# A change to a kernel

A Trainium2 kernel in raw Bass. Each change is traced through the code before it is run; then its result is given, and at the end why.

## The inputs

From the reference program:

~~~python
D_MODEL = 1024
BATCH = 1
SEQ = 512
DEPTH = 2
CONV_WIDTH = 512
CONV_KSIZE = 3
ATTN_HEADS = 8
HEAD_DIM = 64
ATTN_WIDTH = ATTN_HEADS * HEAD_DIM
IDX_HEADS = 8
IDX_DIM = 64
INDEX_TOPK = 256
Q_BLOCK = 128
ROPE_THETA = 10000.0
POOL_WINDOWS = (2, 4, 8, 16)
POOL_GROUPS = 4
POOL_WIDTH = 512
POOL_GROUP_DIM = POOL_WIDTH // POOL_GROUPS
N_BRANCHES = 3
RMS_EPS = 1e-6
IN_SPLITS = (CONV_WIDTH, CONV_WIDTH, CONV_WIDTH, CONV_WIDTH,
             ATTN_WIDTH, ATTN_WIDTH, ATTN_WIDTH, ATTN_WIDTH,
             IDX_HEADS * IDX_DIM, IDX_DIM, IDX_HEADS,
             POOL_WIDTH, POOL_WIDTH,
             N_BRANCHES * D_MODEL)
IN_WIDTH = 4 * CONV_WIDTH + 4 * ATTN_WIDTH + IDX_HEADS * IDX_DIM + IDX_DIM + IDX_HEADS + 2 * POOL_WIDTH + N_BRANCHES * D_MODEL
GRID_W = 64
ATT_Q_HEADS = 8
ATT_KV_HEADS = 2
ATT_Q_W = ATT_Q_HEADS * HEAD_DIM
ATT_KV_W = ATT_KV_HEADS * HEAD_DIM
HY_WIDTH = 512
HY_ORDER = 2
HY_BANDS = 16
HY_EMB = 1 + 2 * HY_BANDS
HY_FFN = 64
def setup_inputs(seed=0):
    out = dict(first_inputs(seed))
    for name, value in second_inputs(seed + 1).items():
        if name != "x":
            out[name + "_2"] = value
    return out
def setup_inputs(seed=0):
    import zlib
    import numpy as np
    out = dict(_drawn_inputs(seed))
    spreads = {}
    factors = {'q_norm_g': 4.753,
     'k_norm_g': 5.339,
     'ln_mix_2': 3.471,
     'attn_qnorm_2': 8.0,
     'attn_knorm_2': 8.0,
     'hy_b1_2': 8.0,
     'hy_b2_2': 6.286,
     'hy_b3_2': 5.17,
     'hy_freq_2': 8.0,
     'gla_b_lr_2': 3.3,
     'gla_onorm_2': 7.817,
     'ln_x_2': 8.0,
     'ln_mem_2': 8.0,
     'x_qnorm_2': 8.0,
     'x_knorm_2': 8.0,
     'ln_mlp_2': 5.617}
    for name, (base, spread) in spreads.items():
        noise = np.random.default_rng([zlib.crc32(name.encode()), seed]).standard_normal(out[name].shape)
        drawn = base * np.exp(spread * noise) if base else spread * noise
        out[name] = __import__('jax').numpy.asarray(drawn.astype(out[name].dtype))
    for name, factor in factors.items():
        out[name] = (out[name] * factor).astype(out[name].dtype)
    return out
~~~

## The kernel

This version passes the check below. Parts that the changes do not touch are left out, as marked.

~~~python
import numpy as np
import concourse.bass as bass
from concourse import mybir
from contextlib import ExitStack
SEQ = 512
CUT = 512
DM = 1024
EPS = 1e-6
NEG = -1e30
GONE = -3e38
BIG = 3e38
MAGIC = 12582912.0
# ... lines 13 to 32 left out
        self.sem, self.n, self.at = sem, 0, {}
    def up(self, *tags):
        self.n += 1
        for t in tags:
            self.at[t] = (self.sem, self.n)
        return self.sem, 1
class Landing:
    def __init__(self, sems):
        self.sems, self.n, self.at = sems, 0, {}
    def up(self, tag):
        i = self.n % len(self.sems)
        self.at[tag] = (self.sems[i], 16 * (self.n // len(self.sems) + 1))
        self.n += 1
        return self.sems[i], 16
# ... lines 47 to 51 left out
    def wait_ge(self, sig, tag):
        if tag in sig.at:
            self.value(*sig.at[tag])
        else:
            sig.at[tag] = (None, 0)
# ... lines 57 to 66 left out
class Unit:
    def __init__(self, kind, *a, src=None, w=(), pj=False, s=False, t=False, o=False):
        self.kind, self.a, self.src, self.w = kind, a, src, list(w)
        self.pj, self.s, self.t, self.o = pj, s, t, o
        self.w0 = None
def vector_splits(u):
    return False
def pe_time(u):
    k, n = u.kind, len(u.w)
    if k in ("vtok", "gvtok", "xv", "xk"):
        return 2.8 if k[0] == "x" else 5.5
    if k == "by":
        return 2.8
    if k == "inv":
        return 3.5
    if k in ("fspec", "uspec"):
        return 3.4
    if n:
# ... lines 85 to 91 stand in the diff
    if k == "ikw":
        return [(("ik", a[0]), 1.2)]
    if k == "iwrope":
        return [(("ik", a[0]), 4.0)]
    if k == "iqrope":
        return [(("iq", *a), 3.8)]
    if k == "idx":
        l, c, i = a
        return [(("iqrope", l, c), 3.2), (("iwrope", l), 3.8), (("idx", l, c, i - 1) if i > 1 else ("idx", l, c - 1, 3), 1.5)]
    if k == "vtok" and a[1] == 0:
        return [(("idx", a[0], 3, 3), 1.8), (("rt", a[0]), 0.5)]
    if k == "sel":
        l, i, r = a
        return [(("sel", l, i, r - 1) if r else ("sel", l, i - 1, 16), 2.4 + 0.2 * i), (("idx", l, 3, 3), 3.0)]
    if k == "k" and a[0] == "b":
        return [(("ysplit", a[1], 1, 1), 4.0)]
    if k == "gate" and a[0] == "b" and a[2] == 1:
        return [(("ysplit", a[1], 1, 1), 4.0)]
# ... lines 110 to 129 left out
    if k == "pv":
        return [(("tr", *a, 3), 1.4), (("atty", *a[1:2], a[2] - 1) if a[0] == "a" else ("bsplit", a[1], a[2] - 1), 1.6)]
    if k == "atty":
        return [(("pv", "a", *a), 0.6), (("agate", *a), 2.0)]
    if k == "bsplit":
        return [(("inv", a[0], 1, 3), 0.0), (("pv", "b", *a), 0.6), (("pbc", *a), 0.9)]
    if k == "by":
        ab, l, br, c = a[:4]
        return [(("split", ("YA", "YB", "YC")[br], (ab, l), 3), 2.0)]
    if k == "pp":
        return [(("pu", *a), 1.0 + 1.7 * (a[1] + 1))]
    if k == "pmix":
        return [(("pp", *a), 5.0)]
    if k == "gscan":
        return [(("gfront", *a, 1), 6.5)]
    if k == "gexp":
        return [(("gscan", a[0], a[1]), 5.0)]
    if k == "gmul":
        return [(("gexp", *a), 3.2), (("gq", a[0], a[1]), 1.2)]
    if k == "gturn":
        return [(("gmul", *a, 1), 3.0)]
    if k == "gstate":
# ... lines 152 to 162 stand in the diff
        l, hp, hh = a
        return [(("gnorm", l, hp), 3.0 + 0.7 * hh), (("go", *a), 1.8)]
    if k == "mnorm":
        return [(("msq", a[0]), 5.0)]
    if k == "msplit":
        return [(("mnorm", a[0]), 2.8 + 1.6 * a[1])]
    if k == "xkss":
        return [(("xk", *a, 1), 1.8)]
    if k == "xk":
        return [(("msplit", a[0], 3), 2.6)]
    if k == "xq":
        return [(("xsc", a[0], a[1] - 2), 0.0)]
    if k == "xqss":
        return [(("xq", *a, 1), 2.8)]
    if k == "xsc":
        l, hd = a
        return [(("xqss", l, hd), 0.5), (("xsc", l, hd - 1), 6.0)]
    if k == "xnrm":
        return [(("xsc", *a), 5.0)]
    if k == "xtr":
        return [(("xnrm", *a), 2.0)]
    if k == "xpv":
        return [(("xtr", a[0], a[1]), 1.4)]
# ... lines 186 to 266 left out
def order_of_work(steps):
# ... lines 268 to 298 left out
    def block_one(l):
        n = l
        H = ("H", n)
        A = ("a", l)
# ... lines 303 to 317 left out
        main = [proj("iq", l, 0, src=H, w=[(*A, "iq", 0)]), Unit("ikw", l, t=True), Unit("iwrope", l)]
        for c in range(4):
            if c < 3:
                main.append(proj("iq", l, c + 1, src=H, w=[(*A, "iq", c + 1)]))
            main.append(Unit("iqrope", l, c))
            main += [Unit("idx", l, c, i, s=True) for i in (1, 2, 3)]
        main += [Unit("rt", n, pj=True)]
        main += [Unit("vtok", l, j, src=H, w=[(*A, "v", j)], s=(j == 0), t=(j == 0)) for j in range(4)]
# ... lines 326 to 330 left out
        main += qk(0)
        for c in range(4):
            nxt = qk(c + 1) if c < 3 else []
            for i in range(4):
                main.append(Unit("sc", "a", l, c, i, s=True))
                main += nxt[:2]
                nxt = nxt[2:]
                if i:
                    main.append(Unit("tr", "a", l, c, i - 1, t=True))
                main.append(Unit("nrm", "a", l, c, i))
            main += nxt
            main.append(proj("agate", l, c, src=H, w=[(*A, "agate", c)]))
            main.append(Unit("tr", "a", l, c, 3, t=True))
            main.append(Unit("pv", "a", l, c, o=True))
            main += [Unit("atty", l, c), Unit("split", "YB", A, c)]
        out = after_norm(n, first) + merged(main, sel, side, picks=PICKS["one"])
# ... lines 347 to 354 left out
    def mix_second(l):
        x = 2 + 3 * l
        H = ("H", x)
        B = ("b", l)
# ... lines 359 to 377 left out
        for o, f in enumerate((f0, f1)):
# ... lines 379 to 388 left out
                Unit("kss", "b", l, 0, pj=True), Unit("vturn", l, t=True), Unit("kbc", "b", l, 0, pj=True),
                Unit("krope", "b", l, 0)] + qc(0)
        main = head
        for c in range(4):
            nxt = qc(c + 1) if c < 3 else []
            for i in range(4):
                main.append(Unit("sc", "b", l, c, i, s=True))
                main += nxt[:1]
                nxt = nxt[1:]
                if i:
                    main.append(Unit("tr", "b", l, c, i - 1, t=True))
            main += [Unit("tr", "b", l, c, 3, t=True), Unit("pbc", l, c, pj=True), Unit("pv", "b", l, c, o=True), Unit("bsplit", l, c)]
        out += merged(tokens, filters, parts, main, gates, gated("b", l, x, 1, ("YB", B), True, False), picks=PICKS["hyena"])
        main = [Unit("rt", x, pj=True), proj("lr", l, src=H, w=[(*B, "lr", 0)])]
        main += [Unit("gfront", l, 0, d, pj=True) for d in range(2)]
        main += [Unit("gscan", l, 0)]
        main += [Unit("gvtok", l, j, src=H, w=[(*B, "gv", j)], s=(j == 0), t=(j == 0)) for j in range(4)]
        for hp in range(2):
# ... lines 407 to 414 stand in the diff
            main += [Unit("gout", l, hp, s=True, o=True), Unit("gnorm", l, hp)]
            main += [proj("go", l, hp, hh, src=H, w=[(*B, "go", 2 * hp + hh)]) for hh in range(2)]
            for hh in range(2):
                main += [Unit("gback", l, hp, hh, pj=True), Unit("split", "YC", B, 2 * hp + hh)]
        out += merged(main, gated("b", l, x, 0, ("YA", B), False, False), picks=PICKS["gla"])
        last = [Unit("gld", l)]
        for c in range(8):
            last.append(proj("by", "b", l, 2, c, False, True, src=("YC", B), w=[(*B, "br", 2, c)]))
            if c:
                last.append(Unit("split", "M", B, c - 1))
        last += [Unit("split", "M", B, 7)] + out_product(x, "wo", l, "b", ("M", B))
        return out + merged(memory(l), last, picks=PICKS["memory"])
    def memory(l):
        B = ("b", l)
        out = [Unit("mld", l), Unit("msq", l), Unit("mnorm", l, pj=True)] + [Unit("msplit", l, j) for j in range(4)]
        for hd in range(4):
            out += [Unit("xk", l, hd, kk, src=("MN", l), w=[(*B, "xk", 2 * hd + kk)], pj=True) for kk in range(2)]
            out += [Unit("xkss", l, hd, pj=True)]
        for half in range(2):
            out += [Unit("xv", l, half, j, src=("MN", l), w=[(*B, "xv", half, j)], t=(j == 0)) for j in range(4)]
        return out
    def cross(l):
        x = 3 + 3 * l
        H = ("H", x)
        B = ("b", l)
        def xq(hd):
            return [proj("xq", l, hd, kk, src=H, w=[(*B, "xq", 2 * hd + kk)]) for kk in range(2)] + [
                Unit("xqss", l, hd, pj=True)]
# ... lines 443 to 448 left out
        sc = [Unit("xsc", l, hd, s=True) for hd in range(4)]
        nrm = [Unit("xnrm", l, hd) for hd in range(4)]
        tr = [Unit("xtr", l, hd, t=True) for hd in range(4)]
        projections = [q[hd][kk] for hd in range(4) for kk in range(2)]
        sums = [q[hd][2] for hd in range(4)]
# ... lines 454 to 456 left out
    def mlp(l, aux):
        x = 4 + 3 * l
        H = ("H", x)
        out = []
        for half in range(2):
# ... lines 462 to 504 left out
def program(nc, ins, place, out, steps=8):
    ctx = ExitStack()
    with ctx:
        def fixed(name, shape, dt=fp32):
            return ctx.enter_context(nc.sbuf_tensor(name, shape, dt))
        H = fixed("H", [128, 8, 2, 512], fp32r)
        WRAW = fixed("WRAW", [128, NRAW, 1024])
        WSP = fixed("WSP", [128, NSP, 2, 1024], fp32r)
        RN = fixed("RN", [128, 512])
        ACC = fixed("ACC", [128, 512])
        def at(first, name, n, dt=fp32):
# ... lines 516 to 528 left out
        FS = at(32, "FS0", 8), at(24, "FS1", 8)
        SKB, FACC, HYT, W3 = (at(48, "SK0", 1), at(64, "SK1", 1)), at(49, "FACC", 2), at(51, "HYT", 2), at(53, "W3", 2)
        HID, WIN, FT = at(55, "HID", 1), at(56, "WIN", 2), at(58, "FT", 4)
        US, TS = (at(53, "US0", 4), at(61, "US1", 4)), at(57, "TS", 4)
        FMT = at(50, "FMT", 5)
        YBC, YAB, MB = at(0, "YBC", 8, fp32r), at(8, "YAB", 8, fp32r), at(24, "MB", 16, fp32r)
        MBG = at(24, "MBG", 16)
        MSB = at(16, "MSB", 8)
        COSB, SINB, KB, VB, QB = at(24, "COSB", 1), at(25, "SINB", 1), at(26, "KB", 2), at(28, "VB", 1), at(29, "QB", 2)
        VF, RXB, PB, PTB, GB = at(35, "VF", 1), at(31, "RXB", 4), at(36, "PB", 4), at(40, "PTB", 8), at(61, "GB", 3)
        WL, LR, RST, GV = at(64, "WL", 1), at(25, "LR", 1), at(26, "RST", 1), at(27, "GV", 4)
        LG, ES, GKQ = at(31, "LG", 4), at(35, "ES", 4), at(39, "GKQ", 2)
        KI, QD, AM, SS = at(41, "KI", 2), at(43, "QD", 2), at(45, "AM", 4), at(49, "SS", 4)
        GS = at(53, "GS", 4)
        MN, MT, KM, VM = at(8, "MN", 8, fp32r), at(57, "MT", 4), at(49, "KM", 4), at(53, "VM", 4)
        MACC, KSQ = at(46, "MACC", 1), at(44, "KSQ", 2)
        YX, XQ, XSQ, XP, XPT = at(8, "YX", 16, fp32r), at(24, "XQ", 4), at(28, "XSQ", 4), at(32, "XP", 8), at(40, "XPT", 4)
        YM, XN, MR = at(0, "YM", 32, fp32r), at(32, "XN", 8), at(40, "MR", 4)
# ... lines 547 to 553 stand in the diff
        IW = fixed("IW", [128, 32])
        banks = [ctx.enter_context(nc.psum_tensor(f"B{i}", [128, 512], fp32)) for i in range(8)]
        S0, S1, T0, T1, O = 3, 4, 5, 6, 7
# ... lines 557 to 563 stand in the diff
        mm_done = Signal(sem("s_mm_done"))
        act_done = Signal(sem("s_act_done"))
        dve_done = Signal(sem("s_dve_done"))
        pool_done = Signal(sem("s_pool_done"))
        hi_done = Signal(sem("s_hi_done"))
        lo_done = Signal(sem("s_lo_done"))
        raw_in = [Landing([sem(f"s_raw{i}")]) for i in range(NRAW)]
        landed = Landing([sem(f"s_landed{i}") for i in range(40)])
        s_out = sem("s_out")
        signals = [mm_done, act_done, dve_done, pool_done, hi_done, lo_done, landed] + raw_in
        plan = order_of_work(steps)
        weights = [k for u in plan for k in u.w]
        NW = len(weights)
        def par(name, i=0, rows=128):
            c = place["par", name] + i
            return PAR[0:rows, c:c + 1]
        def rope_number(ab, what, c):
            if ab == "a":
# ... lines 582 to 668 left out
        for u in plan:
            if u.pj:
                bank_of[(u.kind, *u.a)] = (u.pj - 1) % 3
                pj_engine[u.pj] = u.kind in ("cgate", "pgate", "q", "k", "qss", "kss", "agate", "gate", "facmm", "go", "xq", "xqss", "xk", "xkss", "mnorm", "park", "tokv",
# ... lines 673 to 689 left out
        def index_bank(c, i, hh):
            return ((S0, S1), (T1, O))[(3 * c + i - 1) % 2][hh]
# ... lines 692 to 695 left out
        def token_slice(i):
            return slice((0, 2, 1, 3)[i], 512, 4)
        def tensor(e):
            w = Waits(e)
            drained = {}
            def take(b, sig, tag):
                if b in drained:
                    w.wait_ge(*drained[b])
                drained[b] = (sig, tag)
                return banks[b]
            def take_pj(u):
                return take((u.pj - 1) % 3, act_done if pj_engine[u.pj] else dve_done, ("pj", u.pj))
# ... lines 708 to 711 left out
            def project(u):
                b = take_pj(u) if u.pj else take(merge_bank(u.a[0], u.a[3]), dve_done, ("lo", "M", u.a[0:2], u.a[3]))
# ... lines 714 to 716 left out
                for g in range(len(u.w)):
# ... lines 718 to 720 left out
                    for k in range(kn):
                        rh, rl, tag = src[k0 + k]
                        w.wait_ge(dve_done, tag)
                        if n == 256:
                            cut = slice(256 * (k % 2), 256 * (k % 2) + 256)
# ... lines 726 to 732 left out
            def by_token(u, j, bs, ntok, cut):
# ... lines 734 to 736 left out
                for tq in range(ntok):
                    for kk in range(2):
# ... lines 739 to 741 left out
                        sl = slice(cut * kk + 128 * tq, cut * kk + 128 * tq + 128)
                        R = [x[:, 4 * kk:4 * kk + 4, :].rearrange("p a c -> p (a c)") for x in (hi, lo)]
                        x = mm3(banks[bs[tq]][:, :], (lh[:, sl], ll[:, sl]), R, k == 0, k == 7)
# ... lines 745 to 749 left out
            w.wait_ge(landed, "cst")
            for u in plan:
# ... lines 752 to 754 left out
                elif k in ("vtok", "gvtok"):
                    if a[1] == 0:
                        for i, b in enumerate((S0, S1, T0, T1)):
                            take(b, act_done, ("tok", k, a[0], i))
                    by_token(u, a[1], (S0, S1, T0, T1), 4, 0)
                elif k == "xv":
                    l, half, j = a
                    if j == 0:
                        for i, b in enumerate((T0, T1)):
                            take(b, act_done, ("xvout", l, half, i))
                    by_token(u, j, (T0, T1), 2, 256)
# ... lines 766 to 782 left out
                elif k == "ikw":
                    b = take(T0, dve_done, ("ikw", *a))
# ... lines 785 to 789 left out
                elif k == "idx":
# ... lines 791 to 794 left out
                    for hh in range(2):
                        half = slice(64 * hh, 64 * hh + 64)
                        b = take(index_bank(c, i, hh), dve_done, ("score", l, 3 * c + i - 1, hh))
                        e.matmul(b[:, 0:n], QA[half, c % 2, 128 * i:128 * i + 128], KA[half, 1, 0:n], start=True,
                                 stop=True).then_inc(*mm_done.up(("idx", l, c, i, hh)))
                elif k in ("qss", "kss"):
                    ab, l, c = a
                    b = take_pj(u)
                    for n, what in enumerate(("q", "k") if ab == "a" else ("q",) if k == "qss" else ("k",)):
# ... lines 804 to 815 left out
                elif k == "gback":
# ... lines 817 to 819 left out
                elif k == "sc":
# ... lines 821 to 827 left out
                    for hh in range(2):
                        half = slice(64 * hh, 64 * hh + 64)
                        if ab == "a":
                            b = take((S0, S1)[hh], dve_done, ("smax", ab, l, c, i, hh))
                            q, kk = QA[half, c % 2, 128 * i:128 * i + 128], KA[half, c % 2, 0:n]
                        else:
                            b = take(score_bank(ab, i, hh), act_done, ("exp", ab, l, c, i, hh))
                            q, kk = QB[half, c % 2, 128 * i:128 * i + 128], KB[half, (c // 2 + hh) % 2, :]
                        e.matmul(b[:, 0:n], q, kk, start=True, stop=True).then_inc(*mm_done.up(("sc", ab, l, c, i, hh)))
                elif k == "tr":
# ... lines 838 to 840 left out
                    for hh in range(2):
                        b = take((T0, T1)[hh], (dve_done, act_done)[hh], ("pt", ab, l, c, i, hh))
# ... lines 843 to 850 left out
                elif k == "pv":
                    ab, l, c = a
                    PT = PTA if ab == "a" else PTB
                    b = take(O, dve_done, ("lo", "YB", ("a", l), c) if ab == "a" else ("bsplit", l, c))
# ... lines 855 to 863 left out
                    x.then_inc(*mm_done.up(("pv", *a)))
# ... lines 865 to 875 left out
                elif k == "filt":
                    l, o, tq, d = a
                    b = take((S0, S1)[d], dve_done, ("fbank", *a))
# ... lines 879 to 888 left out
                elif k in ("tokv", "tokx"):
                    l, i = a
                    b = take_pj(u) if u.pj else take((T0, T1, O)[i], act_done, (k, *a))
# ... lines 892 to 894 left out
                elif k in ("fspec", "uspec"):
# ... lines 896 to 905 left out
                    if n == 0:
                        for q, bank in enumerate((S0, S1, O, T0)):
                            by_act = q == 2 or k == "uspec" and q == 0
                            b = take(bank, act_done if by_act else dve_done, ("even", q, k, l, o))
                            x = e.matmul(b[:, :], table[:, 4 * (q // 2) + q % 2, :], right(q % 2, q // 2), start=True, stop=True)
                            x.then_inc(*mm_done.up(("even", q, k, l, o), *([(k, *a)] if q == 3 else [])))
                    else:
                        for sin, bank in enumerate((S0, S1) if j2 == 0 else (O, T0)):
                            b = take(bank, dve_done, ("half", 2 * sin + 1, k, l, o, j2))
# ... lines 915 to 925 left out
                elif k == "hyout":
                    l, c = a
                    b = take((T0, T1)[c % 2], dve_done, (k, *a))
                    w.wait_ge(dve_done, ("hyv", l, 1, 3))
                    turn(b, [HV[:, i, 128 * c:128 * c + 128] for i in range(4)], 4, (k, *a))
                elif k == "vturn":
                    b = take(T0, act_done, (k, *a))
# ... lines 933 to 942 left out
                elif k == "gturn":
                    l, hp = a
                    for d in range(2):
                        b = take((T0, T1)[d], (act_done, dve_done)[d], ("kd", l, hp, d))
                        w.wait_ge(dve_done, ("gmul", l, hp, d))
                        turn(b, [LG[:, 2 * hp + d, 128 * i:128 * i + 128] for i in range(4)], 4, ("gturn", l, hp, d))
                elif k == "gstate":
                    l, hp, d = a
                    bs = [take(b, dve_done, ("grun", l, hp, d)) for b in (S0, S1)]
                    w.wait_ge((act_done, dve_done)[d], ("kd", l, hp, d))
                    w.wait_ge(act_done, ("tok", "gvtok", l, 3))
                    kd = ES[:, 2 * hp + d, :]
                    for n in range(8):
                        rows = slice(64 * (n % 2), 64 * (n % 2) + 64)
                        for hh in range(2):
                            x = e.matmul(bs[n % 2][64 * hh:64 * hh + 64, 128 * (n // 2):128 * (n // 2) + 128],
                                         kd[rows, 128 * (n // 2) + 64 * hh:128 * (n // 2) + 64 * hh + 64],
# ... lines 960 to 973 stand in the diff
                    w.wait_ge(pool_done, ("gmask", l, hp, 0))
                    w.wait_ge(pool_done, ("gmask", l, hp, 1))
# ... lines 976 to 984 stand in the diff
                            last = (n, d) == [s for s in states if s[0] == n][-1]
                            for hh in range(2):
                                half = slice(64 * hh, 64 * hh + 64)
                                x = e.matmul(bs[hh][rows, out_], QD[half, d, 64 * n:64 * n + 64],
                                             SS[half, 2 * d + n // 4, 128 * (n % 4):128 * (n % 4) + 128], start=False, stop=last)
                    x.then_inc(*mm_done.up((k, *a)))
                elif k == "mnorm":
                    b = take_pj(u)
                    w.wait_ge(dve_done, ("macc", a[0], 3))
                    e.matmul(b[:, 0:256], ones, MACC[:, 0, 0:256], start=True, stop=False)
                    e.matmul(b[:, 0:256], ones, MACC[:, 0, 256:512], start=False, stop=True).then_inc(*mm_done.up((k, *a)))
                elif k == "xkss":
                    l, hd = a
                    b = take_pj(u)
                    for kk in range(2):
                        w.wait_ge(act_done, ("xksq", l, hd, kk))
                        x = e.matmul(b[:, 0:256], ones, KSQ[:, kk, 0:256], start=kk == 0, stop=kk == 1)
                    x.then_inc(*mm_done.up((k, *a)))
                elif k == "xqss":
# ... lines 1004 to 1011 left out
                elif k == "xsc":
# ... lines 1013 to 1015 left out
                    for i in range(4):
                        if i % 2 == 0:
                            b = take((S0, S1)[i // 2], act_done, ("xexp", l, hd, i + 1))
# ... lines 1019 to 1021 left out
                        if i % 2:
                            x.then_inc(*mm_done.up(("xsc", l, hd, i // 2)))
                elif k == "xtr":
                    l, hd = a
                    w.wait_ge(dve_done, ("xnrm", l, hd, 3))
                    for kk in range(2):
                        b = take((T0, T1)[kk], (dve_done, act_done)[kk], ("xpt", l, hd, kk))
                        turn(b, [XP[:, 4 * (hd % 2) + i, 128 * kk:128 * kk + 128] for i in range(4)], 4, ("xtr", l, hd, kk))
# ... lines 1030 to 1040 left out
        def scalar(e):
# ... lines 1042 to 1059 left out
            w.wait_ge(landed, "cst")
# ... lines 1061 to 1065 left out
            for u in plan:
# ... lines 1067 to 1150 left out
                elif k in ("vtok", "gvtok") and a[1] == 3:
# ... lines 1152 to 1155 left out
                    V = VA4 if k == "vtok" else GV
                    for i, b in enumerate((S0, S1, T0, T1)):
                        e.activation(V[:, i, :], banks[b][:, :], ACT.Copy, scale=SM[:, n % 2, i:i + 1]).then_inc(
                            *act_done.up(("tok", k, l, i)))
                elif k == "vturn":
                    w.wait_ge(mm_done, (k, *a))
                    e.activation(VB[:, 0, :], banks[T0][:, :], ACT.Copy).then_inc(*act_done.up((k, *a)))
# ... lines 1163 to 1212 left out
                elif k == "tr":
# ... lines 1214 to 1216 left out
                    if i == 0 and c:
                        w.wait_ge(mm_done, ("pv", ab, l, c - 1))
                    w.wait_ge(mm_done, ("tr", ab, l, c, i, 1))
                    e.activation(PT[:, 4:4 + nk, 128 * i:128 * i + 128],
                                 banks[T1][:, 0:128 * nk].rearrange("p (k q) -> p k q", q=128), ACT.Copy).then_inc(
# ... lines 1222 to 1237 left out
                elif k in ("tokv", "tokx"):
# ... lines 1239 to 1242 left out
                    b = pj(u) if u.pj else banks[(T0, T1, O)[i]]
                    e.activation((HV if k == "tokv" else HX)[:, i, :], b[:, :], ACT.Copy).then_inc(
                        *act_done.up((k, *a), *([("pj", u.pj)] if u.pj else [])))
                elif k in ("fspec", "uspec"):
# ... lines 1247 to 1252 left out
                    for h, b in enumerate((S0, O)):
# ... lines 1254 to 1267 left out
                elif k == "gexp":
# ... lines 1269 to 1272 left out
                    if hp:
                        w.wait_ge(mm_done, ("gout", l, 0))
                    w.wait_ge(dve_done, ("scan", l, hp, d))
                    e.activation(KI[:, d, :], B, ACT.Exp, scale=-1.0 / 16).then_inc(*act_done.up(("gki", *a)))
                    e.activation(QD[:, d, :], B, ACT.Exp, scale=1.0 / 16).then_inc(*act_done.up(("gqd", *a)))
                    if hp:
                        w.wait_ge(dve_done, ("grun", l, 0, d))
# ... lines 1280 to 1283 left out
                elif k == "gturn":
                    l, hp = a
                    w.wait_ge(mm_done, ("gturn", l, hp, 0))
                    e.activation(ES[:, 2 * hp, :], banks[T0][:, :], ACT.Copy).then_inc(*act_done.up(("kd", l, hp, 0)))
                elif k == "gout":
                    l, hp = a
                    w.wait_ge(mm_done, (k, *a))
                    for hh, b in enumerate((O, S0)):
# ... lines 1292 to 1294 left out
                elif k == "gnorm":
# ... lines 1296 to 1306 left out
                elif k == "mnorm":
# ... lines 1308 to 1314 left out
                elif k == "xk":
                    l, hd, kk = a
                    if hd:
                        w.wait_ge(mm_done, ("xkss", l, hd - 1))
# ... lines 1319 to 1323 left out
                elif k == "xkss":
# ... lines 1325 to 1330 left out
                elif k == "xv" and a[2] == 3:
                    l, half, j = a
                    w.wait_ge(mm_done, (k, *a))
                    for i, b in enumerate((T0, T1)):
                        e.activation(VM[:, 2 * i + half, :], banks[b][:, :], ACT.Copy).then_inc(*act_done.up(("xvout", l, half, i)))
                elif k == "xq":
                    l, hd, kk = a
                    if hd > 1:
                        w.wait_ge(mm_done, ("xsc", l, hd - 2, 1))
# ... lines 1340 to 1342 left out
                elif k == "xqss":
# ... lines 1344 to 1349 left out
                elif k == "xsc":
# ... lines 1351 to 1353 left out
                    if hd > 1:
                        w.wait_ge(mm_done, ("xtr", l, hd - 2, 1))
# ... lines 1356 to 1359 left out
                elif k == "xtr":
# ... lines 1361 to 1363 left out
                    w.wait_ge(mm_done, ("xtr", l, hd, 1))
                    e.activation(XPT[:, 2 * (hd % 2) + 1, :], banks[T1][:, :], ACT.Copy).then_inc(*act_done.up(("xpt", l, hd, 1)))
        def gpsimd(e):
# ... lines 1367 to 1380 left out
            for u in plan:
# ... lines 1382 to 1428 left out
                        e.tensor_tensor(HX[:, j, :], HX[:, j, :], FACC[:, 0, :], ALU.mult).then_inc(*pool_done.up((k, l, j)))
                elif k == "uim":
                    l, o, j2, part = a
                    s = (l, o, j2)
                    U, F = spectrum("uspec", o, j2), spectrum("fspec", o, j2)
                    t3, t4 = terms(j2)[2:]
                    if part == 0:
                        w.wait_ge(pool_done, ("im1", l, o, 0) if j2 else ("facc", l, 1, 3, 1))
                        w.wait_ge(dve_done, ("half", 1, "uspec", *s))
                        e.tensor_tensor(t3, U[1], F[1], ALU.mult).then_inc(*pool_done.up(("m0", *s)))
                        w.wait_ge(dve_done, ("half", 3, "uspec", *s))
                        e.tensor_tensor(t4, U[3], F[3], ALU.mult).then_inc(*pool_done.up(("m1", *s)))
                        w.wait_ge(pool_done, ("m1", *s))
                        e.tensor_tensor(t3, t3, t4, ALU.subtract).then_inc(*pool_done.up(("re1", *s)))
                    else:
                        w.wait_ge(pool_done, ("re1", *s))
                        e.tensor_tensor(F[1], U[3], F[1], ALU.mult).then_inc(*pool_done.up(("m2", *s)))
                        e.tensor_tensor(F[3], U[1], F[3], ALU.mult).then_inc(*pool_done.up(("m3", *s)))
# ... lines 1447 to 1461 stand in the diff
                    t = MR[:, c % 4, :]
                    e.tensor_tensor(t, t, t, ALU.mult).then_inc(*pool_done.up((k, *a)))
        def vector(e):
            w = Waits(e)
            def by_factor(u, o, n=None):
                w.wait_ge(mm_done, (u.kind, *u.a))
                return e.tensor_tensor(o, pj(u)[:, :], RN[:, :], ALU.mult)
            def in_bank(u):
                w.wait_ge(mm_done, (u.kind, *u.a))
                e.tensor_tensor(pj(u)[:, :], pj(u)[:, :], RN[:, :], ALU.mult).then_inc(*dve_done.up(("scaled", u.pj)))
            def rest(hi, lo, src, *tags):
                e.tensor_tensor(lo, src, hi.bitcast(fp32), ALU.subtract).then_inc(*dve_done.up(*tags))
            def rope(ab, l, what, c):
                x, o = rope_tiles(ab, what, c)[0], turned_tile(ab, what, c)
                cos, sin = (COSA, SINA) if ab == "a" else (COSB, SINB)
                t = (ab, l, what, c)
                w.wait_ge(landed, ("cos", ab, l))
# ... lines 1479 to 1487 left out
            def spread_keys(ab, l, c):
                wide = rope_tiles(ab, "k", c)[1].rearrange("p (n f) -> p n f", f=64)
                w.wait_ge(dve_done, ("k8", ab, l, c))
                e.tensor_copy(wide, k_factors(ab, c).unsqueeze(2).to_broadcast([128, 8, 64])).then_inc(
                    *dve_done.up(("kspread", ab, l, c)))
            def short_conv(src, ready, o, w3, mid, *tags):
# ... lines 1494 to 1496 left out
                for n, j in enumerate(taps):
                    d = j - mid
                    a, b = (slice(-d, 512), slice(0, 512 + d)) if d < 0 else (slice(0, 512 - d), slice(d, 512))
# ... lines 1500 to 1502 left out
            def sine(l, h, b, fr):
# ... lines 1504 to 1514 left out
                for i, c in enumerate((c1, c2, c3)):
# ... lines 1516 to 1527 left out
            w.wait_ge(landed, "cst")
# ... lines 1529 to 1532 left out
            for u in plan:
# ... lines 1534 to 1598 left out
                elif k == "bsplit":
# ... lines 1600 to 1602 left out
                    w.wait_ge(mm_done, ("pv", "b", l, c))
# ... lines 1604 to 1643 left out
                elif k == "ikw":
                    w.wait_ge(mm_done, (k, *a))
                    e.tensor_scalar(IW[:, :], banks[T0][:, 0:32], 8.0 ** -0.5, None, ALU.mult).then_inc(*dve_done.up((k, *a)))
# ... lines 1647 to 1667 left out
                elif k == "sel":
# ... lines 1669 to 1671 left out
                    if r == 0:
                        w.wait_ge(dve_done, ("score", l, 8 + i, 1))
                        e.tensor_tensor(z[:, 128 * i:n], z[:, 128 * i:n], causal, ALU.add).then_inc(*dve_done.up(("m", l, i, -1)))
# ... lines 1675 to 1710 left out
                elif k == "sc":
# ... lines 1712 to 1714 left out
                    if ab == "a":
                        bias = BIAS[:, i - 1, 0:n] if i else causal
# ... lines 1717 to 1741 left out
                elif k == "tr":
                    ab, l, c, i = a
                    if ab == "b":
# ... lines 1745 to 1753 left out
                        e.tensor_copy(wide, m[:, 6:8].unsqueeze(2).to_broadcast([128, 2, 64])).then_inc(
# ... lines 1755 to 1757 left out
                    if i == 0 and c:
                        w.wait_ge(mm_done, ("pv", ab, l, c - 1))
                    w.wait_ge(mm_done, ("tr", ab, l, c, i, 0))
                    e.tensor_copy(PT[:, 0:nk, 128 * i:128 * i + 128],
                                  banks[T0][:, 0:128 * nk].rearrange("p (k q) -> p k q", q=128)).then_inc(
                        *dve_done.up(("pt", ab, l, c, i, 0)))
                elif k == "atty":
                    l, c = a
                    w.wait_ge(act_done, ("agate", l, c))
                    w.wait_ge(mm_done, ("pv", "a", l, c))
# ... lines 1768 to 1794 left out
                elif k == "fm0":
                    l = a[0]
                    if not l:
                        w.wait_ge(mm_done, ("pv", "a", 1, 3))
# ... lines 1799 to 1838 left out
                elif k in ("fspec", "uspec"):
                    l, o, n = a
                    if n == 0:
                        X, Z = spectrum(k, o, 0), spectrum(k, o, 1)
                        for h, (b0, b1) in enumerate(((S0, S1), (O, T0))):
# ... lines 1844 to 1861 left out
                    for h, b in enumerate((S0, S1) if j2 == 0 else (O, T0)):
# ... lines 1863 to 1868 left out
                        e.tensor_tensor(X[2 * h + 1], p, q, ALU.subtract).then_inc(*dve_done.up(("half", 2 * h + 1, k, *s)))
# ... lines 1870 to 1884 left out
                elif k == "ysplit":
                    l, o, j2 = a
                    F, T = spectrum("fspec", o, j2), terms(j2)
                    for h, (p, q, ready) in enumerate(((T[0], T[2], "re"), (F[2], F[3], "im"))):
# ... lines 1889 to 1900 left out
                elif k == "hyout":
# ... lines 1902 to 1905 left out
                    e.tensor_tensor(xp, banks[(T0, T1)[c % 2]][:, :].rearrange("p (e h n) -> p e h n", e=2, h=2), xp,
# ... lines 1907 to 1947 left out
                elif k == "gexp":
                    l, hp, d = a
                    lg, B = LG[:, 2 * hp + d, :], ES[:, 2 * hp + d, :]
                    B3 = B.rearrange("p (n c) -> p n c", c=64)
                    last = B3[:, :, 63:64] if d == 0 else B3[:, :, 0:1]
                    w.wait_ge(dve_done, ("scan", l, hp, d))
                    e.tensor_tensor(lg.rearrange("p (n c) -> p n c", c=64), last.to_broadcast([128, 8, 64]), B3,
                                    ALU.subtract).then_inc(*dve_done.up(("gdiff", *a)))
                elif k == "gmul":
                    l, hp, d = a
                    lg = LG[:, 2 * hp + d, :]
                    w.wait_ge(dve_done, ("gq", l, hp))
                    w.wait_ge(act_done, ("gkd", *a))
                    e.tensor_tensor(KI[:, d, :], KI[:, d, :], GKQ[:, 0, :], ALU.mult).then_inc(*dve_done.up(("gki", *a)))
                    e.tensor_tensor(QD[:, d, :], QD[:, d, :], GKQ[:, 1, :], ALU.mult).then_inc(*dve_done.up(("gqd", *a)))
                    e.tensor_tensor(lg, lg, GKQ[:, 0, :], ALU.mult).then_inc(*dve_done.up((k, *a)))
                elif k == "gturn":
                    l, hp = a
                    w.wait_ge(act_done, ("gkd", l, hp, 1))
# ... lines 1967 to 1979 stand in the diff
                    w.wait_ge(act_done, ("gdec", *a))
                    if hp:
                        w.wait_ge(mm_done, ("gout", l, 0))
                    at_ = [SS[:, 2 * d + n // 4, 128 * (n % 4):128 * (n % 4) + 128] for n in range(8)]
                    seq = list(range(7)) if d == 0 else list(range(7, 0, -1))
                    for j, n in enumerate(seq):
                        nx = n + 1 if d == 0 else n - 1
                        ds = banks[(S0, S1)[n % 2]][:, 128 * (n // 2):128 * (n // 2) + 128]
                        if j == 0:
                            x = e.tensor_copy(at_[nx], ds)
                        else:
                            w.wait_ge(dve_done, ("grun0", *a, j - 1))
                            x = e.scalar_tensor_tensor(at_[nx], at_[n], SM[:, 12 + d, n:n + 1], ds, ALU.mult, ALU.add)
                        x.then_inc(*dve_done.up(("grun0", *a, j), *([("grun", *a)] if j == 6 else [])))
                elif k == "gout":
                    for hh in range(2):
                        w.wait_ge(act_done, ("gsq", *a, hh))
                        e.reduce_sum(SM[:, 11, 4 * hh:4 * hh + 4], GS[:, hh, :].rearrange("p (i e) -> p i e", e=128), AX.X).then_inc(
                            *dve_done.up(("gsum", *a, hh)))
                elif k == "gnorm":
# ... lines 2000 to 2003 left out
                    for hh, b in enumerate((O, S0)):
                        o = banks[b][:, :].rearrange("p (i e) -> p i e", e=128)
                        f = r[:, 4 * hh:4 * hh + 4].unsqueeze(2).to_broadcast([128, 4, 128])
                        e.tensor_tensor(GS[:, hh, :].rearrange("p (i e) -> p i e", e=128), o, f, ALU.mult).then_inc(
                            *dve_done.up(("gscaled", *a, hh)))
                elif k == "gback":
# ... lines 2010 to 2021 left out
                elif k == "mnorm":
# ... lines 2023 to 2036 left out
                elif k == "xkss":
# ... lines 2038 to 2045 left out
                elif k == "xqss":
# ... lines 2047 to 2052 left out
                elif k == "xsc":
# ... lines 2054 to 2057 left out
                    for h in range(2):
                        w.wait_ge(mm_done, ("xsc", l, hd, h))
# ... lines 2060 to 2062 left out
                    w.wait_ge(dve_done, ("xqss", l, hd))
# ... lines 2064 to 2074 left out
                elif k == "xtr":
# ... lines 2076 to 2078 left out
                    w.wait_ge(mm_done, ("xtr", l, hd, 0))
                    e.tensor_copy(XPT[:, 2 * (hd % 2), :], banks[T0][:, :]).then_inc(*dve_done.up(("xpt", l, hd, 0)))
# ... lines 2081 to 2093 left out
        def sync(e):
# ... lines 2095 to 2107 left out
            def exchange(ab, l, what, c, sig, tag):
# ... lines 2109 to 2117 left out
                for i in range(4):
                    if ab == "a":
                        o, s = slice(32 * i, 32 * i + 32), slice(32 * (i ^ 1), 32 * (i ^ 1) + 32)
                        load(xr[o], x[s], ("rot", ab, l, what, c, i))
                    else:
                        o, s = slice(32 * i, 32 * i + 16), slice(32 * i + 16, 32 * i + 32)
# ... lines 2124 to 2126 left out
            load(CST[:, :, :], ins["cst"], "cst")
# ... lines 2128 to 2130 left out
            for u in plan:
# ... lines 2132 to 2229 left out
                elif k == "gld":
                    l = a[0]
                    w.wait_ge(mm_done, ("gout", l, 1))
# ... lines 2233 to 2270 left out
            s.n = 0
        block = ctx.enter_context(nc.Block())
        @block.tensor
        def _(e):
            tensor(e)
        @block.vector
        def _(e):
            vector(e)
        @block.scalar
        def _(e):
            scalar(e)
        @block.gpsimd
        def _(e):
            gpsimd(e)
        @block.sync
        def _(e):
            sync(e)
# ... lines 2288 to 2302 stand in the diff
    ang = np.arange(512, dtype=f)[:, None] * inv[None, :]
    rope[0, 0] = np.cos(ang).T[(p % 64) % 32]
    rope[0, 1] = np.sin(ang).T[(p % 64) % 32] * np.where(p % 64 < 32, f(-1), f(1))[:, None]
    inv = (f(10000.0) ** (-np.arange(16, dtype=f) / f(16))).astype(f)
    t = np.arange(512)
    pos = np.stack([t // 64, t % 64], 1).astype(f)
    ang = (pos[:, :, None] * inv).astype(f)
    q = p % 64
    rope[1, 0] = np.cos(ang)[:, q // 32, q % 16].T
    rope[1, 1] = np.sin(ang)[:, q // 32, q % 16].T * np.where(p % 32 < 16, f(-1), f(1))[:, None]
    k["rope"] = rope
    cnt = np.zeros((4, 16), f)
    for g in range(4):
        cnt[g] = f(1) / np.minimum(np.arange(16) + 1, 2 << g).astype(f)
    k["cnt"] = np.broadcast_to(cnt.reshape(1, 64), (128, 64)).copy()
    L = 512
    tn = np.arange(L, dtype=f) / f(L - 1)
# ... lines 2320 to 2332 left out
def layout(x):
    k = tables()
    place = {}
    ins = {n: k[n] for n in ("cst", "rope", "cnt", "zpos", "win")}
# ... lines 2337 to 2353 left out
    for l in range(2):
# ... lines 2355 to 2357 left out
        for i, n in enumerate(names):
# ... lines 2359 to 2368 left out
        for br, n in enumerate(("w_out_conv", "w_out_attn", "w_out_pool")):
# ... lines 2370 to 2385 left out
        for br, n in enumerate(("w_br_attn_2", "w_br_hyena_2", "w_br_gla_2")):
# ... lines 2387 to 2391 left out
        for half in range(2):
# ... lines 2393 to 2398 left out
    for j in range(4):
        sl = slice(128 * j, 128 * j + 128)
        if j < 2:
            add("wd", ("dft", "f", j), np.concatenate([fm(k[n][:, sl]) for n in ("C", "Sn")], 1))
        add("wd", ("dft", "i", j), np.concatenate([fm(k[n].T[0:256, sl]) for n in ("C", "Sn")], 1))
# ... lines 2404 to 2410 left out
    def col(name, a):
        place["par", name] = sum(q.shape[1] for q in par)
        b = np.zeros((128, a.shape[1]), np.float32)
# ... lines 2414 to 2439 left out
    par.append(np.zeros((128, PB_COLS - n), np.float32))
# ... lines 2441 to 2443 left out
    w12 = np.zeros((2, 64, 128), np.float32)
# ... lines 2445 to 2465 left out
~~~

## The check

Each version is built for the chip and then run in the instruction-level simulator with its race detector on. The run must end, and the outputs must be finite and agree with the reference within bounds. A version can fail by a data race, a semaphore race, a deadlock, NaN or inf, wrong values, a read of memory that it has not written, or a refusal by the build. The simulator fills memory that was never written with NaN and refuses most reads of bytes that still belong to an earlier tile.

## Change 1, to the kernel above

~~~diff
--- before.py
+++ after.py
@@ -85,7 +85,7 @@
         return 5.5 * n
     return {"facmm": 0.9, "rt": 0.8, "pmix": 0.9, "idx": 0.4, "qss": 0.9, "kss": 0.9, "sc": 1.0, "tr": 0.9, "pv": 2.8, "fm1": 0.9,
             "fm2": 0.9, "kbc": 0.9, "pbc": 0.45, "filt": 0.9, "fsum": 0.9, "tokv": 0.5, "tokx": 0.5, "hyout": 0.5, "vturn": 0.5, "gfront": 0.9, "gturn": 0.9,
-            "gstate": 0.7, "ginside": 1.1, "gout": 3.7, "gback": 0.5, "mnorm": 0.9, "xkss": 0.9, "xqss": 0.9, "xsc": 3.4, "xtr": 0.9,
+            "gstate": 0.7, "ginside": 2.0, "gout": 3.7, "gback": 0.5, "mnorm": 0.9, "xkss": 0.9, "xqss": 0.9, "xsc": 3.4, "xtr": 0.9,
             "xpv": 1.8}.get(k, 0.0)
 def needs(u):
     k, a = u.kind, u.a
@@ -152,11 +152,10 @@
         l, hp, d = a
         return [(("gturn", l, hp), 1.5), (("gstate", l, hp, 0), 3.8)][:1 + d]
     if k == "ginside":
-        l, hp, hh = a
-        return [(("gturn", l, hp), 1.5), (("ginside", l, hp, 0), 1.8)][:1 + hh]
+        return [(("gturn", *a), 1.5)]
     if k == "gout":
         l, hp = a
-        return [(("gstate", l, hp, 1), 4.0), (("ginside", l, hp, 1), 5.2), (("gnorm", l, hp - 1), 1.6)]
+        return [(("gstate", l, hp, 1), 4.0), (("ginside", l, hp), 4.2), (("gnorm", l, hp - 1), 1.6)]
     if k == "gnorm":
         return [(("gout", *a), 3.0)]
     if k == "gback":
@@ -407,8 +406,8 @@
             main += [proj("gk", l, hp, src=H, w=[(*B, "gk", hp)]), proj("gq", l, hp, src=H, w=[(*B, "gq", hp)])]
             main += [Unit("gexp", l, hp, 0), Unit("gexp", l, hp, 1), Unit("gmul", l, hp, 0), Unit("gmul", l, hp, 1)]
             main += [Unit("gturn", l, hp, t=True)]
-            main += [Unit("gstate", l, hp, 0, s=True), Unit("ginside", l, hp, 0, t=True), Unit("grun", l, hp, 0)]
-            main += [Unit("gstate", l, hp, 1, s=True), Unit("ginside", l, hp, 1, t=True), Unit("grun", l, hp, 1)]
+            main += [Unit("gstate", l, hp, 0, s=True), Unit("ginside", l, hp, t=True), Unit("grun", l, hp, 0)]
+            main += [Unit("gstate", l, hp, 1, s=True), Unit("grun", l, hp, 1)]
             if hp == 0:
                 main += [Unit("gfront", l, 1, d, pj=True) for d in range(2)]
                 main += [Unit("gscan", l, 1)]
@@ -547,7 +546,7 @@
         XLS = {0: PA, 1: PA, 2: at(40, "XLB", 4), 3: at(60, "XLC", 4)}
         SQA, SQB, SQC, SQD = at(49, "SQA", 2), at(62, "SQB", 2), at(44, "SQC", 2), at(47, "SQD", 2)
         fixed("ARENA", [128, ARENA, 512])
-        CST = fixed("CST", [128, 6, 128])
+        CST = fixed("CST", [128, 5, 128])
         PAR = fixed("PAR", [128, PB_COLS])
         EPSC = fixed("EPSC", [128, 2])
         SM = fixed("SM", [128, 16, 16])
@@ -557,7 +556,7 @@
         parked = nc.dram_tensor("parked", [2, 12, 128, 512], fp32, kind="Internal").ap()
         xs = [nc.dram_tensor(f"xs{i}", [8, 128, 512], fp32, kind="Internal").ap() for i in range(2)]
         eye, ones, pair = CST[:, 0, :], CST[:, 1, :], CST[:, 2, :]
-        causal, maskf, maskb = CST[:, 3, :], CST[:, 4, :], CST[:, 5, :]
+        causal, masks = CST[:, 3, :], CST[:, 4, :]
         eps = EPSC[:, 0:1]
         def sem(name):
             return ctx.enter_context(nc.semaphore(name))
@@ -960,14 +959,16 @@
                                          GV[rows, n // 2, 256 * hp + 128 * hh:256 * hp + 128 * hh + 128], start=True, stop=True)
                     x.then_inc(*mm_done.up((k, *a)))
                 elif k == "ginside":
-                    l, hp, hh = a
-                    half = slice(64 * hh, 64 * hh + 64)
+                    l, hp = a
+                    bs = [take(b, dve_done, ("gclamp", l, hp, hh)) for hh, b in enumerate((T0, T1))]
                     for d in range(2):
-                        b = take((T0, T1)[d], dve_done, ("gclamp", l, hp, hh, d))
-                        for i in range(4):
-                            sl = slice(128 * i, 128 * i + 128)
-                            x = e.matmul(b[:, sl], KI[half, d, sl], QD[half, d, sl], start=True, stop=True)
-                        x.then_inc(*mm_done.up(("ginside", l, hp, hh, d)))
+                        for n in range(8):
+                            sl = slice(64 * n, 64 * n + 64)
+                            for hh in range(2):
+                                half = slice(64 * hh, 64 * hh + 64)
+                                x = e.matmul(bs[hh][64 * (n % 2):64 * (n % 2) + 64, 256 * d + 64 * (n // 2):256 * d + 64 * (n // 2) + 64],
+                                             KI[half, d, sl], QD[half, d, sl], start=True, stop=True)
+                    x.then_inc(*mm_done.up((k, *a)))
                 elif k == "gout":
                     l, hp = a
                     bs = [take(b, dve_done, ("gscaled", l, hp, hh)) for hh, b in enumerate((O, S0))]
@@ -976,9 +977,12 @@
                     w.wait_ge(dve_done, ("grun", l, hp, 1))
                     for i in range(4):
                         out_ = slice(128 * i, 128 * i + 128)
-                        for hh in range(2):
-                            e0 = 256 * hp + 128 * hh
-                            e.matmul(bs[hh][:, out_], AM[:, 2 * hh, out_], GV[:, i, e0:e0 + 128], start=True, stop=False)
+                        for n in (2 * i, 2 * i + 1):
+                            rows = slice(64 * (n % 2), 64 * (n % 2) + 64)
+                            for hh in range(2):
+                                e0 = 256 * hp + 128 * hh
+                                e.matmul(bs[hh][rows, out_], AM[rows, 2 * hh, 64 * i:64 * i + 64], GV[rows, i, e0:e0 + 128],
+                                         start=True, stop=False)
                         states = [(n, d) for d in range(2) for n in (2 * i, 2 * i + 1) if (n, d) not in ((0, 0), (7, 1))]
                         for n, d in states:
                             rows = slice(64 * (n % 2), 64 * (n % 2) + 64)
@@ -1447,15 +1451,15 @@
                         w.wait_ge(pool_done, ("m3", *s))
                         e.tensor_tensor(F[3], F[3], F[1], ALU.add).then_inc(*pool_done.up(("im1", *s)))
                 elif k == "ginside":
-                    l, hp, hh = a
-                    for d in range(2):
-                        mk = (maskf if d == 0 else maskb).unsqueeze(1).to_broadcast([128, 4, 128])
-                        x = AM[:, 2 * hh + d, :].rearrange("p (i c) -> p i c", c=128)
-                        w.wait_ge(dve_done, ("gclamp", l, hp, hh, d))
-                        e.tensor_tensor(x, x, mk, ALU.mult).then_inc(*pool_done.up(("gm", l, hp, hh, d)))
-                    w.wait_ge(pool_done, ("gm", l, hp, hh, 1))
-                    e.tensor_tensor(AM[:, 2 * hh, :], AM[:, 2 * hh, :], AM[:, 2 * hh + 1, :], ALU.add).then_inc(
-                        *pool_done.up(("gmask", l, hp, hh)))
+                    l, hp = a
+                    mk = masks.rearrange("p (d c) -> p d c", d=2).unsqueeze(2).to_broadcast([128, 2, 4, 64])
+                    for hh in range(2):
+                        x = AM[:, 2 * hh, :].rearrange("p (d i c) -> p d i c", d=2, c=64)
+                        w.wait_ge(dve_done, ("gclamp", l, hp, hh))
+                        e.tensor_tensor(x, x, mk, ALU.mult).then_inc(*pool_done.up(("gm", l, hp, hh)))
+                        w.wait_ge(pool_done, ("gm", l, hp, hh))
+                        e.tensor_tensor(AM[:, 2 * hh, 0:256], AM[:, 2 * hh, 0:256], AM[:, 2 * hh, 256:512], ALU.add).then_inc(
+                            *pool_done.up(("gmask", l, hp, hh)))
                 elif k == "w1":
                     l, half, c = a
                     w.wait_ge(dve_done, (k, *a))
@@ -1967,13 +1971,13 @@
                     w.wait_ge(mm_done, ("gturn", l, hp, 1))
                     e.tensor_copy(ES[:, 2 * hp + 1, :], banks[T1][:, :]).then_inc(*dve_done.up(("kd", l, hp, 1)))
                 elif k == "ginside":
-                    l, hp, hh = a
-                    for d in range(2):
-                        if hp:
-                            w.wait_ge(mm_done, ("gout", l, 0))
-                        w.wait_ge(mm_done, ("ginside", l, hp, hh, d))
-                        e.tensor_scalar(AM[:, 2 * hh + d, :], banks[(T0, T1)[d]][:, :], BIG, -BIG, ALU.min, ALU.max).then_inc(
-                            *dve_done.up(("gclamp", l, hp, hh, d)))
+                    l, hp = a
+                    if hp:
+                        w.wait_ge(mm_done, ("gout", l, 0))
+                    w.wait_ge(mm_done, (k, *a))
+                    for hh, b in enumerate((T0, T1)):
+                        e.tensor_scalar(AM[:, 2 * hh, :], banks[b][:, :], BIG, -BIG, ALU.min, ALU.max).then_inc(
+                            *dve_done.up(("gclamp", l, hp, hh)))
                 elif k == "grun":
                     l, hp, d = a
                     w.wait_ge(mm_done, ("gstate", *a))
@@ -2288,15 +2292,14 @@
 def tables():
     f = np.float32
     k = {}
-    cst = np.zeros((128, 6, 128), f)
+    cst = np.zeros((128, 5, 128), f)
     p = np.arange(128)
     same = (p[:, None] // 64) == (p[None, :] // 64)
     cst[:, 0] = np.eye(128)
     cst[:, 1] = 1
     cst[:, 2] = same
     cst[:, 3] = np.where(p[None, :] <= p[:, None], 0, NEG)
-    cst[:, 4] = same & (p[:, None] <= p[None, :])
-    cst[:, 5] = same & (p[:, None] > p[None, :])
+    cst[:, 4] = np.where(p[None, :] < 64, p[:, None] % 64 <= p[None, :], p[:, None] % 64 > p[None, :] - 64)
     k["cst"] = cst
     rope = np.zeros((2, 2, 128, 512), f)
     inv = (f(1.0) / (f(10000.0) ** (np.arange(0, 64, 2, dtype=f) / f(64)))).astype(f)
~~~

### Trace

1. The hunks, in order.
- `pe_time`: the estimate for `ginside` goes from 1.1 to 2.0.
- `needs`: `ginside` keyed `(l, hp)`; `gout` refers to that key.
- Plan: one `ginside` unit per `hp`, between `gstate 0` and `grun 0`.
- `CST` shrinks to `[128, 5, 128]`; `maskf`, `maskb` become `masks`.
- Tensor `ginside`: 32 matmuls of 64×64×64, bank T0 for hh=0, T1 for hh=1, one `mm_done` increment.
- Tensor `gout`: the opening matmul becomes two 64-row matmuls per `hh` into banks O, S0.
- GpSimd `ginside`: mask and add on `AM[:, 2*hh]`; tags `gm`, `gmask`.
- Vector `ginside`: clamp T0, T1 into `AM[:, 0]`, `AM[:, 2]`; tag `("gclamp", l, hp, hh)`.
- `tables`: one combined mask in `cst[:, 4]`.

2. Tensor `ginside`, coverage. The output is `bs[hh][64*(n%2):+64, 256*d + 64*(n//2):+64]`.
- d=0, n=0: partitions 0:64, columns 0:64.
- d=0, n=1: partitions 64:128, columns 0:64.
- d=1, n=2: partitions 0:64, columns 320:384.
- d=1, n=7: partitions 64:128, columns 448:512.
Sixteen blocks of 64×64 fill each bank once, so the whole-bank clamp reads nothing unwritten. Every matmul has `start=True, stop=True`; cleared written-bits leave data alone.

3. Row tiles in `ginside`. Operands are `KI[half, d, sl]`, `QD[half, d, sl]`: both start at partition 64*hh. Row tile 0 writes only T0, row tile 64 only T1. No bank receives two row tiles within the unit.

4. Waits on `ginside` inputs. KI and QD are last written by vector `gmul`, before the instruction tagged `("gmul", l, hp, d)`. `gturn` on the tensor engine waits on that tag for both d and precedes `ginside`. Bank reuse: `take(T0)` waits on `drained[T0] = (act_done, ("kd", l, hp, 0))`, `take(T1)` on `(dve_done, ("kd", l, hp, 1))`. Both copies belong to `gturn`, earlier in the plan. Whether `merged` puts another T user between them is decided by lines left out; the `drained` chain follows plan order either way.

5. Vector `ginside`. It waits on `("ginside", l, hp)`, incremented by the last matmul. The Trainium skill, TensorE: Matmul & The Clock Gate, states that matmuls end in program order, so that increment covers all 32. For hp=1 the overwrite of AM waits on `("gout", l, 0)`, and `gout` had waited on both `gmask` tags. The tags `("gclamp", l, hp, hh)` match those given to `take`. A cycle? Order is tensor: gstate0, ginside, gstate1, gout; vector: ginside, grun0, grun1. `gstate1` waits on `grun0`, which needs `gstate0` and, by queue, the clamps, which need `ginside`. All point backwards. The removed second unit took only its own `gclamp` and `ginside` waits with it.

6. GpSimd. `masks` `[128,128]` is viewed as (d=2, c=64) and broadcast to `[128,2,4,64]`; x is `(d i c)` = 2×4×64 = 512, matching column 256*d + 64*i + c. All operands are SBUF. The multiply waits on `gclamp`, the add on `gm`. `gout` waits on `("gmask", l, hp, 0)` and `(…, 1)`, both still produced.

7. Mask values. Partition p is key position p%64 in its chunk. Column c<64: `p%64 <= c`, the old forward mask. Column c≥64: `p%64 > c-64`, the old backward mask. After the add, `AM[rows, 2*hh, 64*i:64*i+64]` holds chunk n = 2i + n%2, keys on partitions, queries on columns. `GV[rows, i, e0:e0+128]` holds the same key tokens; the output rows are the queries of that chunk. The arithmetic equals the old block-diagonal product. `cst` and `CST` both have 5 planes.

8. Written-bits in `gout`. For i=0: n=0 writes partitions 0:64, n=1 partitions 64:128, each `start=True`. The Trainium skill, PSUM — Partial Sum Buffer, states that a first matmul clears bits over its bank only on the quadrants it writes. So n=1 leaves the bits of n=0 set, and the state matmuls accumulate. At i=1 the clears hit columns 0:128, whose groups are complete. At i=0 chunk 0 gets state (0,1), chunk 1 gets (1,0), (1,1); at i=3 chunk 7 gets (7,0). Each group has a stop. Values hold.

9. Row tiles in `gout`. Do two row tiles write one bank without a wait? The row tile follows the start partition of the operands. Sequence for i=0, as (row tile, bank, output partitions):
- 1: (0, O, 0:64), opening n=0, hh=0
- 2: (0, S0, 0:64)
- 3: (64, O, 64:128), opening n=1
- 4: (64, S0, 64:128)
- states d=0: `(1,0)`: 5: hh=0, `QD[0:64]`: (0, O, 64:128); 6: hh=1, `QD[64:128]`: (64, S0, 64:128)
- states d=1: `(0,1)`: 7: (0, O, 0:64); 8: (64, S0, 0:64)
Matmul 3 from row tile 64 and matmul 5 from row tile 0 write bank O, partitions 64:128, columns 0:128: the same bank, quadrants and bytes, two places apart. Matmul 2 (row tile 0) and 8 (row tile 64) do the same on S0, partitions 0:64.

10. Middle and last trips. For i=1 the states begin with `(2,0)`: matmul 6 is (64, S0, 0:64) against matmul 2 (0, S0, 0:64); matmul 7 is (0, O, 64:128) against matmul 3 (64, O, 64:128). For i=3 the same pairs recur. The loop holds no `wait_ge` and no increment until `x.then_inc` after it.

11. Is the pair ordered by the queue? Ending in program order does not prevent overlap: the TensorE page says matmuls in distinct row groups run concurrently, starting a few nanoseconds apart, and a matmul lasts far longer. The Trainium skill, PSUM — Partial Sum Buffer, states that different row tiles cannot access one bank at the same time, that software must synchronise them, and that such writes into one bank and quadrant raise the collision error at four or more columns. These write 128 columns. Before the change the opening matmul used all 128 rows, occupying every row group, and the states kept row tile 0 on O and row tile 64 on S0; `gstate` likewise maps `rows` to `bs[n % 2]`. The new opening picks the row tile by n and the bank by hh, which breaks that mapping. No printed line closes it.

12. Operand legality. In `gout`'s opening lhsT and rhs both start at 64*(n%2), output at 0 or 64. In `ginside` the column tile can differ from the row tile, with starts 0 or 64, all permitted positions. SBUF use falls by 512 bytes per partition.

13. Weighing. Coverage, masks, tags, written-bits and the wait graph all close. One fault stands: unsynchronised writes from row tiles 0 and 64 into banks O and S0 in `gout`, present in program order on every schedule, first met at l=0, hp=0, i=0. The values would be right if the matmuls ran serially, so the expected failure is the bank conflict rather than wrong numbers. The forecast is a data race of the PSUM bank kind.

Verdict before the run: it fails with a data race (chance of passing: 25 in 100).

### Result

The version failed with a data race.

~~~text
PsumBankConflict: PSUM bank conflict (core 0): PE WRITE(B7) and the earlier PE WRITE(B7) both use PSUM bank 7, partitions 64-95, and nothing orders them: the earlier instruction is PE instruction #6386 and engine PE is only synchronized with PE instructions through #6369. PSUM collision: two Tensor Engine matmuls from different row tiles (stationary operands at SBUF partitions 64 and 0, tiling mode 64x64) write the same PSUM bank quadrant (partitions 64-127 and 64-127) without ordering. The PE array runs different row tiles of one tiling mode concurrently; on trn2 this is NRT error 1004 (PSUM_COLLISION) at 4 or more fp32 columns per matmul and silently wrong sums at 1-2 columns.
Prior Instruction I-7224 :  PE Matmult out=[dt.float32@B7_set+32768:[[512, 64], [1, 128]]] in=[dt.float32@GV_set+131072:[[2048, 64], [1, 128]], dt.float32@AM_set+131072:[[2048, 64], [1, 64]]] start_tensor_calc=True stop_tensor_calc=False tile_size=(64, 64) tile_position=(64, 64) 
Current Instruction I-7226 :  PE Matmult out=[dt.float32@B7_set+32768:[[512, 64], [1, 128]]] in=[dt.float32@SS_set+128:[[2048, 64], [1, 128]], dt.float32@QD_set+64:[[1024, 64], [1, 64]]] start_tensor_calc=False stop_tensor_calc=False tile_size=(64, 64) tile_position=(0, 64) 
~~~

## Trying a fix

Steps 9 to 11 already found it: bank 7 is `O`. The prior instruction is the opening from `AM` and `GV` at partition 64 (matmul 3); the current one reads `QD` and `SS` at partition 0 (matmul 5). The opening has to use all 128 rows again, so `AM` must be block-diagonal; masking with `pair` supplies the zeros.

~~~diff
--- before.py
+++ after.py
@@ -978,10 +978,7 @@
                     for i in range(4):
                         out_ = slice(128 * i, 128 * i + 128)
-                        for n in (2 * i, 2 * i + 1):
-                            rows = slice(64 * (n % 2), 64 * (n % 2) + 64)
-                            for hh in range(2):
-                                e0 = 256 * hp + 128 * hh
-                                e.matmul(bs[hh][rows, out_], AM[rows, 2 * hh, 64 * i:64 * i + 64], GV[rows, i, e0:e0 + 128],
-                                         start=True, stop=False)
+                        for hh in range(2):
+                            e0 = 256 * hp + 128 * hh
+                            e.matmul(bs[hh][:, out_], AM[:, 2 * hh, out_], GV[:, i, e0:e0 + 128], start=True, stop=False)
                         states = [(n, d) for d in range(2) for n in (2 * i, 2 * i + 1) if (n, d) not in ((0, 0), (7, 1))]
                         for n, d in states:
@@ -1459,5 +1456,10 @@
                         e.tensor_tensor(x, x, mk, ALU.mult).then_inc(*pool_done.up(("gm", l, hp, hh)))
                         w.wait_ge(pool_done, ("gm", l, hp, hh))
-                        e.tensor_tensor(AM[:, 2 * hh, 0:256], AM[:, 2 * hh, 0:256], AM[:, 2 * hh, 256:512], ALU.add).then_inc(
+                        e.tensor_tensor(AM[:, 2 * hh + 1, 0:256], AM[:, 2 * hh, 0:256], AM[:, 2 * hh, 256:512], ALU.add).then_inc(
+                            *pool_done.up(("gadd", l, hp, hh)))
+                        w.wait_ge(pool_done, ("gadd", l, hp, hh))
+                        both = AM[:, 2 * hh + 1, 0:256].rearrange("p (i c) -> p i c", c=64).unsqueeze(2).to_broadcast([128, 4, 2, 64])
+                        own = pair.rearrange("p (h c) -> p h c", h=2).unsqueeze(1).to_broadcast([128, 4, 2, 64])
+                        e.tensor_tensor(AM[:, 2 * hh, :].rearrange("p (i h c) -> p i h c", h=2, c=64), both, own, ALU.mult).then_inc(
                             *pool_done.up(("gmask", l, hp, hh)))
                 elif k == "w1":
~~~

Bank `O` then sees only 128-row openings and row tile 0, bank `S0` only openings and row tile 64, as in the passing kernel. The clamped sums are finite, so `pair` yields exact zeros and the old block-diagonal product. The compact 32 products and single mask plane stay. `AM` planes 1 and 3 are scratch for GpSimd again, and `gadd` orders the extra multiply. The remaining risk is its four-dimensional broadcast or a left-out user of those planes; both look small. Chance of passing: 90 in 100.

The patched version was refused by the build.

~~~text
IndexError: index -1 for dimension 0 is out of range [0, 128) for [128, 4, 2, 64]. Note bass does not support negative indexing.
  line 2467, in kernel: program(nc, aps, place, out)
  line 2274, in program: run(Count())
  line 1384, in gpsimd: if own[-1] != pool_done.n:
~~~

### A second try, on top of the first

The run shows nothing against the first cause: the patch fell short through a name, and the build stopped before any instruction was simulated. In `gpsimd` line 1384 reads `own[-1] != pool_done.n`, so `own` is a sequence that the function keeps, likely of earlier `pool_done` counts; the lines that make it are left out. The first patch assigned `own` the view of `pair` with shape `[128, 4, 2, 64]`. A later pass through line 1384 then took index -1 of dimension 0, which the message refuses. The shape itself was accepted. The repair has to leave the names of `gpsimd` alone. Both broadcast views are therefore written inside the call, which also removes `both`, a name that a left-out line might use. The arithmetic, the tags and the opening in `gout` stay as in the first patch.

~~~diff
--- before.py
+++ after.py
@@ -1459,8 +1459,8 @@
                             *pool_done.up(("gadd", l, hp, hh)))
                         w.wait_ge(pool_done, ("gadd", l, hp, hh))
-                        both = AM[:, 2 * hh + 1, 0:256].rearrange("p (i c) -> p i c", c=64).unsqueeze(2).to_broadcast([128, 4, 2, 64])
-                        own = pair.rearrange("p (h c) -> p h c", h=2).unsqueeze(1).to_broadcast([128, 4, 2, 64])
-                        e.tensor_tensor(AM[:, 2 * hh, :].rearrange("p (i h c) -> p i h c", h=2, c=64), both, own, ALU.mult).then_inc(
-                            *pool_done.up(("gmask", l, hp, hh)))
+                        e.tensor_tensor(AM[:, 2 * hh, :].rearrange("p (i h c) -> p i h c", h=2, c=64),
+                                        AM[:, 2 * hh + 1, 0:256].rearrange("p (i c) -> p i c", c=64).unsqueeze(2).to_broadcast([128, 4, 2, 64]),
+                                        pair.rearrange("p (h c) -> p h c", h=2).unsqueeze(1).to_broadcast([128, 4, 2, 64]),
+                                        ALU.mult).then_inc(*pool_done.up(("gmask", l, hp, hh)))
                 elif k == "w1":
                     l, half, c = a
~~~

No name that `gpsimd` keeps is assigned by the patch any more, so line 1384 reads its own sequence again. The bank fault stays closed by the 128-row opening, and `gadd` orders the multiply after the add. What remains is whether GpSimd takes two inputs with a zero step, and whether a left-out line relies on planes 46 or 48 earlier than before. Neither looks likely. Chance of passing: 88 in 100.

The patched version passed the check.

The pass confirms that the PSUM conflict is gone and that the added multiply gives values within bounds; it was not run on a chip. The patch cures the fault. It gives up the 64-row opening and adds a GpSimd multiply per `hh`. "The opening has to use all 128 rows again" is false: semaphore waits between the row tiles could order them. The first patch's sentence on banks `O` and `S0` holds only within `gout`: `gstate` writes `S0` from row tile 0, and the waits on `grun` order those writes before `gout`. The purpose of `own` is a guess, because the lines that make it are left out.

## Why change 1 failed

Different row tiles of one tiling mode run concurrently and must not write one bank quadrant unsynchronised. The rule comes from the message and from the Trainium skill, PSUM — Partial Sum Buffer, which agree. Before the change each bank in `gout` took its 64-row state writes from one row tile only, and the opening used all 128 rows. A chip would be harmed too (not run): at 128 columns the skill page gives error 1004.

The trace in hindsight. Step 9 decided it, and step 11 supplied the rule.

The last sentence of step 5 is too narrow: the removed unit's tensor `take` calls waited on the first unit's `gclamp` tags, and it also held a `gm` wait and, for hp=1, a repeated `gout` wait. The merged unit keeps a `gm` wait for each `hh` and one `gout` wait, and takes each bank once, so nothing needed was lost.

Step 4 rested on left-out lines: whether `merged` places another user of T0 or T1 between `gturn` and `ginside`.

The second pair named in step 9, row tiles 0 and 64 on S0, comes later in issue order and is not in the message. The patched version lacks it, because its opening uses all 128 rows.

The patched version keeps the tensor `ginside` and `masks` as the change wrote them and passes, which supports steps 2, 3 and the mask half of step 7 in the simulator. The values claimed for the split opening in steps 7 and 8 were not compared with the reference, since the run that had it stopped at the conflict.

To carry over. When a 128-row matmul is split into 64-row matmuls in raw Bass, list row tile (operand start partition), bank and output quadrant for it and for every neighbouring matmul up to the next wait that covers its completion. Two row tiles of one tiling mode that write one bank quadrant need such a wait or an explicit drain between them, even inside one accumulation group.
